# Final RMS norm: gain applied early on the scalar engine into a new buffer, and the output stored in pieces

A Trainium2 kernel in raw Bass, reviewed for correctness before it was run.

## The reference

~~~python
import jax
import jax.numpy as jnp
from jax import lax
import numpy as np
D_MODEL = 1024
BATCH = 1
SEQ = 256
DEPTH = 2
GRID_W = 64
CTX_LEN = 256
EPS = 1e-6
POOL_WIDTH = 512
POOL_WINDOWS = (2, 4, 8, 16)
POOL_GROUP = POOL_WIDTH // len(POOL_WINDOWS)
HY_WIDTH = 512
HY_EMB = 33
HY_BANDS = (HY_EMB - 1) // 2
HY_FILTER_HIDDEN = 64
MLA_HEADS = 8
QK_NOPE = 64
QK_ROPE = 32
QK_DIM = QK_NOPE + QK_ROPE
V_HEAD = 64
Q_LORA = 384
KV_LORA = 256
MLA_SCALE = QK_DIM ** -0.5
ROPE_BASE = 10000.0
Q_BLOCK = 128
D_FF = 4 * D_MODEL
N_BRANCH = 3
N_MOD = 6
OFF_POOL = 0
OFF_HY = OFF_POOL + POOL_WIDTH
OFF_Q = OFF_HY + 3 * HY_WIDTH
OFF_KV = OFF_Q + Q_LORA
OFF_GATE = OFF_KV + KV_LORA + QK_ROPE
D_IN = OFF_GATE + N_BRANCH * D_MODEL
kernel_name = 'hybrid_pool_hyena_mla_prefix_dit'
def rmsnorm(x, g):
    xf = x.astype(jnp.float32)
    y = xf * lax.rsqrt(jnp.mean(xf * xf, axis=-1, keepdims=True) + EPS)
    return (y * g.astype(jnp.float32)).astype(x.dtype)
def axial_rope_tables(n_rows):
    f32 = jnp.float32
    rows = jnp.repeat(jnp.arange(n_rows, dtype=f32), GRID_W)
    cols = jnp.tile(jnp.arange(GRID_W, dtype=f32), n_rows)
    half = QK_ROPE // 2
    inv = ROPE_BASE ** (-jnp.arange(0, half, 2, dtype=f32) / half)
    ar = rows[:, None] * inv
    ac = cols[:, None] * inv
    ang = jnp.concatenate([ar, ar, ac, ac], axis=-1)
    return jnp.cos(ang), jnp.sin(ang)
def apply_axial_rope(x, cos, sin):
    q = QK_ROPE // 4
    rot = jnp.concatenate([-x[..., q:2 * q], x[..., :q], -x[..., 3 * q:], x[..., 2 * q:3 * q]], axis=-1)
    return x * cos.astype(x.dtype) + rot * sin.astype(x.dtype)
def pool_mixer(p, w_group, scale):
    f32 = jnp.float32
    b_, L, _ = p.shape
    pf = p.astype(f32)
    cs = jnp.concatenate([jnp.zeros((b_, 1, POOL_WIDTH), f32), jnp.cumsum(pf, axis=1)], axis=1)
    t = jnp.arange(L)
    outs = []
    for gi, w in enumerate(POOL_WINDOWS):
        lo = jnp.clip(t - w // 2, 0, L)
        hi = jnp.clip(t + w // 2, 0, L)
        sl = slice(gi * POOL_GROUP, (gi + 1) * POOL_GROUP)
        csg = cs[:, :, sl]
        mean = (jnp.take(csg, hi, axis=1) - jnp.take(csg, lo, axis=1)) / (hi - lo).astype(f32)[None, :, None]
        outs.append(mean - pf[:, :, sl])
    u = jnp.stack(outs, axis=2).astype(p.dtype)
    u = jnp.einsum('blgc,gcd->blgd', u, w_group).reshape(b_, L, POOL_WIDTH)
    return u * scale
def short_conv(u, w, b):
    up = jnp.pad(u, ((0, 0), (1, 1), (0, 0)))
    return up[:, :-2] * w[0] + up[:, 1:-1] * w[1] + up[:, 2:] * w[2] + b
def hyena_filter(L, w1, b1, freq1, w2, b2, freq2, w3, decay):
    f32 = jnp.float32
    t = jnp.linspace(0.0, 1.0, L, dtype=f32)[:, None]
    omega = 2.0 * np.pi * jnp.arange(L, dtype=f32)[:, None] / L
    bands = jnp.linspace(1e-4, HY_BANDS - 1, HY_BANDS, dtype=f32)[None, :]
    z = jnp.concatenate([t, jnp.cos(omega * bands), -jnp.sin(omega * bands)], axis=-1)
    hid = jnp.sin(freq1.astype(f32) * (z @ w1.astype(f32) + b1.astype(f32)))
    hid = jnp.sin(freq2.astype(f32) * (hid @ w2.astype(f32) + b2.astype(f32)))
    h = (hid @ w3.astype(f32)).reshape(L, 2, HY_WIDTH)
    h = h * jnp.exp(-t[:, :, None] * jnp.abs(decay.astype(f32)))
    h_fwd, h_bwd = h[:, 0], h[1:, 1]
    l1 = jnp.sum(jnp.abs(h_fwd), axis=0) + jnp.sum(jnp.abs(h_bwd), axis=0)
    filt = jnp.concatenate([h_fwd, jnp.zeros((1, HY_WIDTH), f32), h_bwd[::-1]], axis=0)
    return filt / l1
def long_conv(u, filt):
    L = u.shape[1]
    u_f = jnp.fft.rfft(u.astype(jnp.float32), n=2 * L, axis=1)
    f_f = jnp.fft.rfft(filt, n=2 * L, axis=0)
    y = jnp.fft.irfft(u_f * f_f[None], n=2 * L, axis=1)[:, :L]
    return y.astype(u.dtype)
def hyena_mixer(u, lp):
    L = u.shape[1]
    x0, x1, v = jnp.split(short_conv(u, lp['hy_conv_w'], lp['hy_conv_b']), 3, axis=-1)
    filt = hyena_filter(L, lp['hy_f_w1'], lp['hy_f_b1'], lp['hy_f_freq1'], lp['hy_f_w2'],
                        lp['hy_f_b2'], lp['hy_f_freq2'], lp['hy_f_w3'], lp['hy_decay'])
    zv = v * x1
    return x0 * (long_conv(zv, filt) + zv * lp['hy_bias'])
def mla_query(c_q, q_norm_g, w_uq, cos, sin):
    b_, L, _ = c_q.shape
    q = (rmsnorm(c_q, q_norm_g) @ w_uq).reshape(b_, L, MLA_HEADS, QK_DIM)
    if cos is None:
        return q
    q_pe = apply_axial_rope(q[..., QK_NOPE:], cos[None, :, None, :], sin[None, :, None, :])
    return jnp.concatenate([q[..., :QK_NOPE], q_pe], axis=-1)
def mla_kv(c_kv, kv_norm_g, w_ukv, cos, sin):
    b_, L, _ = c_kv.shape
    kv = (rmsnorm(c_kv[..., :KV_LORA], kv_norm_g) @ w_ukv).reshape(b_, L, MLA_HEADS, QK_NOPE + V_HEAD)
    k_nope, v = kv[..., :QK_NOPE], kv[..., QK_NOPE:]
    k_pe = c_kv[..., KV_LORA:]
    if cos is not None:
        k_pe = apply_axial_rope(k_pe, cos[None], sin[None])
    k_pe = jnp.broadcast_to(k_pe[:, :, None, :], (b_, L, MLA_HEADS, QK_ROPE))
    return jnp.concatenate([k_nope, k_pe], axis=-1), v
def attend(q, k, v):
    s = jnp.einsum('bqhd,bkhd->bhqk', q, k).astype(jnp.float32) * MLA_SCALE
    p = jax.nn.softmax(s, axis=-1).astype(v.dtype)
    return jnp.einsum('bhqk,bkhd->bqhd', p, v)
def blocked_attend(q, k, v):
    b_, L, H, dk = q.shape
    qb = q.reshape(b_, L // Q_BLOCK, Q_BLOCK, H, dk).transpose(1, 0, 2, 3, 4)
    ob = lax.map(lambda qi: attend(qi, k, v), qb)
    return ob.transpose(1, 0, 2, 3, 4).reshape(b_, L, H, V_HEAD)
def token_mix(proj, k_ctx, v_ctx, lp, cos, sin):
    b_, L, _ = proj.shape
    ga, gb, gc = jnp.split(jax.nn.sigmoid(proj[..., OFF_GATE:]), N_BRANCH, axis=-1)
    a = pool_mixer(proj[..., OFF_POOL:OFF_HY], lp['pool_w'], lp['pool_scale']) @ lp['pool_out']
    b = hyena_mixer(proj[..., OFF_HY:OFF_Q], lp) @ lp['hy_out']
    q = mla_query(proj[..., OFF_Q:OFF_KV], lp['q_norm_g'], lp['w_uq'], cos, sin)
    if cos is None:
        o = attend(q, k_ctx, v_ctx)
    else:
        k_lat, v_lat = mla_kv(proj[..., OFF_KV:OFF_GATE], lp['kv_norm_g'], lp['w_ukv'], cos, sin)
        o = blocked_attend(q, jnp.concatenate([k_ctx, k_lat], axis=1), jnp.concatenate([v_ctx, v_lat], axis=1))
    cm = o.reshape(b_, L, MLA_HEADS * V_HEAD) @ lp['w_o']
    return (ga * a + gb * b + gc * cm) @ lp['w_out']
def sq_relu_mlp(x, w1, w2):
    return jnp.square(jax.nn.relu(x @ w1)) @ w2
def setup_inputs(seed: int = 0) -> dict:
    key = jax.random.key(seed)
    ks = iter(jax.random.split(key, 40))
    f32 = jnp.float32
    def nrm(shape, s):
        return jax.random.normal(next(ks), shape, f32) * s
    def gain(shape):
        return 1.0 + nrm(shape, 0.02)
    L_ = DEPTH
    return {
        'x': nrm((BATCH, SEQ, D_MODEL), 1.0),
        'c': nrm((BATCH, D_MODEL), 1.0),
        'ctx': nrm((BATCH, CTX_LEN, D_MODEL), 1.0),
        'c_ctx': nrm((D_MODEL,), 1.0),
        'w_mod': nrm((L_, D_MODEL, N_MOD * D_MODEL), 0.5 * D_MODEL ** -0.5),
        'b_mod': nrm((L_, N_MOD * D_MODEL), 0.02),
        'norm1_g': gain((L_, D_MODEL)),
        'norm2_g': gain((L_, D_MODEL)),
        'w_in': nrm((L_, D_MODEL, D_IN), D_MODEL ** -0.5),
        'pool_w': nrm((L_, len(POOL_WINDOWS), POOL_GROUP, POOL_GROUP), POOL_GROUP ** -0.5),
        'pool_scale': 1.0 + nrm((L_, POOL_WIDTH), 0.1),
        'pool_out': nrm((L_, POOL_WIDTH, D_MODEL), POOL_WIDTH ** -0.5),
        'hy_conv_w': nrm((L_, 3, 3 * HY_WIDTH), 3 ** -0.5),
        'hy_conv_b': nrm((L_, 3 * HY_WIDTH), 0.02),
        'hy_f_w1': nrm((L_, HY_EMB, HY_FILTER_HIDDEN), HY_EMB ** -0.5),
        'hy_f_b1': nrm((L_, HY_FILTER_HIDDEN), 0.1),
        'hy_f_freq1': 1.0 + nrm((L_, HY_FILTER_HIDDEN), 0.1),
        'hy_f_w2': nrm((L_, HY_FILTER_HIDDEN, HY_FILTER_HIDDEN), HY_FILTER_HIDDEN ** -0.5),
        'hy_f_b2': nrm((L_, HY_FILTER_HIDDEN), 0.1),
        'hy_f_freq2': 1.0 + nrm((L_, HY_FILTER_HIDDEN), 0.1),
        'hy_f_w3': nrm((L_, HY_FILTER_HIDDEN, 2 * HY_WIDTH), HY_FILTER_HIDDEN ** -0.5),
        'hy_decay': jax.random.uniform(next(ks), (L_, 2, HY_WIDTH), f32, 3.0, 15.0),
        'hy_bias': nrm((L_, HY_WIDTH), 0.5),
        'hy_out': nrm((L_, HY_WIDTH, D_MODEL), HY_WIDTH ** -0.5),
        'q_norm_g': gain((L_, Q_LORA)),
        'w_uq': nrm((L_, Q_LORA, MLA_HEADS * QK_DIM), Q_LORA ** -0.5),
        'kv_norm_g': gain((L_, KV_LORA)),
        'w_ukv': nrm((L_, KV_LORA, MLA_HEADS * (QK_NOPE + V_HEAD)), KV_LORA ** -0.5),
        'w_o': nrm((L_, MLA_HEADS * V_HEAD, D_MODEL), (MLA_HEADS * V_HEAD) ** -0.5),
        'w_out': nrm((L_, D_MODEL, D_MODEL), D_MODEL ** -0.5),
        'w_ff1': nrm((L_, D_MODEL, D_FF), D_MODEL ** -0.5),
        'w_ff2': nrm((L_, D_FF, D_MODEL), D_FF ** -0.5),
        'final_g': gain((D_MODEL,)),
    }
def reference(x, c, ctx, c_ctx, w_mod, b_mod, norm1_g, norm2_g, w_in, pool_w, pool_scale, pool_out,
              hy_conv_w, hy_conv_b, hy_f_w1, hy_f_b1, hy_f_freq1, hy_f_w2, hy_f_b2, hy_f_freq2, hy_f_w3,
              hy_decay, hy_bias, hy_out, q_norm_g, w_uq, kv_norm_g, w_ukv, w_o, w_out, w_ff1, w_ff2,
              final_g):
    ROWS = x.shape[1] // GRID_W
    cos, sin = axial_rope_tables(ROWS)
    s_lat = jax.nn.silu(c)
    s_ctx = jax.nn.silu(c_ctx)
    h, hc = x, ctx
    for l in range(DEPTH):
        lp = {
            'pool_w': pool_w[l], 'pool_scale': pool_scale[l], 'pool_out': pool_out[l],
            'hy_conv_w': hy_conv_w[l], 'hy_conv_b': hy_conv_b[l],
            'hy_f_w1': hy_f_w1[l], 'hy_f_b1': hy_f_b1[l], 'hy_f_freq1': hy_f_freq1[l],
            'hy_f_w2': hy_f_w2[l], 'hy_f_b2': hy_f_b2[l], 'hy_f_freq2': hy_f_freq2[l],
            'hy_f_w3': hy_f_w3[l], 'hy_decay': hy_decay[l], 'hy_bias': hy_bias[l], 'hy_out': hy_out[l],
            'q_norm_g': q_norm_g[l], 'w_uq': w_uq[l], 'kv_norm_g': kv_norm_g[l], 'w_ukv': w_ukv[l],
            'w_o': w_o[l], 'w_out': w_out[l],
        }
        last = l == DEPTH - 1
        sh1, sc1, g1, sh2, sc2, g2 = jnp.split((s_lat @ w_mod[l] + b_mod[l])[:, None, :], N_MOD, axis=-1)
        mod_c = s_ctx @ w_mod[l] + b_mod[l]
        sh1c, sc1c = mod_c[:D_MODEL], mod_c[D_MODEL:2 * D_MODEL]
        xn = rmsnorm(h, norm1_g[l]) * (1 + sc1) + sh1
        xnc = rmsnorm(hc, norm1_g[l]) * (1 + sc1c) + sh1c
        if last:
            proj_c = None
            ckv_c = xnc @ w_in[l][:, OFF_KV:OFF_GATE]
        else:
            proj_c = xnc @ w_in[l]
            ckv_c = proj_c[..., OFF_KV:OFF_GATE]
        k_c, v_c = mla_kv(ckv_c, kv_norm_g[l], w_ukv[l], None, None)
        h = h + g1 * token_mix(xn @ w_in[l], k_c, v_c, lp, cos, sin)
        h = h + g2 * sq_relu_mlp(rmsnorm(h, norm2_g[l]) * (1 + sc2) + sh2, w_ff1[l], w_ff2[l])
        if not last:
            g1c, sh2c, sc2c, g2c = jnp.split(mod_c[2 * D_MODEL:], 4)
            hc = hc + g1c * token_mix(proj_c, k_c, v_c, lp, None, None)
            hc = hc + g2c * sq_relu_mlp(rmsnorm(hc, norm2_g[l]) * (1 + sc2c) + sh2c, w_ff1[l], w_ff2[l])
    return rmsnorm(h, final_g)
_drawn_inputs = setup_inputs
def setup_inputs(seed=0):
    import zlib
    import numpy as np
    out = dict(_drawn_inputs(seed))
    spreads = {}
    factors = {'ctx': 4.965,
     'norm1_g': 8.0,
     'norm2_g': 35.728,
     'pool_scale': 12.507,
     'hy_conv_b': 8.0,
     'hy_f_b1': 8.0,
     'hy_f_freq1': 8.0,
     'hy_f_b2': 8.0,
     'hy_f_freq2': 8.0,
     'hy_decay': 6.828,
     'q_norm_g': 51.543,
     'w_uq': 2.795,
     'kv_norm_g': 53.289,
     'final_g': 2.729}
    for name, (base, spread) in spreads.items():
        noise = np.random.default_rng([zlib.crc32(name.encode()), seed]).standard_normal(out[name].shape)
        drawn = base * np.exp(spread * noise) if base else spread * noise
        out[name] = jnp.asarray(drawn.astype(out[name].dtype))
    for name, factor in factors.items():
        out[name] = (out[name] * factor).astype(out[name].dtype)
    return out
~~~

## The kernel before

This version passed the check below.

Parts that the change does not touch are left out, as marked.

~~~python
import numpy as np
import concourse.bass as bass
from concourse import mybir
from contextlib import ExitStack
D = 1024
KB = D // 128
GATE_PARTS = {"c0": 0, "c1": 4, "a0": 0, "a1": 2, "a2": 4, "b0": 0, "b1": 3, "b2": 6}
B_PARTS = ("b0", "b1", "b2")
SEQ = 256
CTX = 256
T = SEQ + CTX
DEPTH = 2
EPS = 1e-6
POOL_WINDOWS = (2, 4, 8, 16)
HY = 512
HYB = HY // 128
HY_EMB = 33
HIDDEN = 64
HEADS = 8
NOPE = 64
ROPE = 32
QK = NOPE + ROPE
VH = 64
QL = 384
QB = QL // 128
KVL = 256
KVB = KVL // 128
SCALE = QK ** -0.5
GRID_W = 64
FF = 4 * D
OFF_HY = 512
OFF_Q = OFF_HY + 3 * HY
OFF_KV = OFF_Q + QL
OFF_GATE = OFF_KV + KVL + ROPE
VECTORS = 6
GROUPS = DEPTH * VECTORS
SLOTS = 4
AHEAD = 3
MOD_FIRST = 2 * KB
PAIR_SLOTS = 4
WAVE = 4
WAVE_BANKS = (2, 3, 0, 1)
MOD_SLOTS = 2
MOD_COLS = D // 4
PAD = 8
NFREQ = 2 * SEQ // 2
SHIFT = 48
ROOM = 64
# ... lines 49 to 69 left out
BY_ACT = (*("gate_" + b for b in GATE_PARTS), "pool", "ff1a", "ff1b")
BANKS_OF = {"wo": 2, "pool_out": 2, "hy_out": 2, "ff2a": 0.5, "ff2b": 0.5, "uq": 2, "ukv": 4, "pool_w": 4}
# ... lines 72 to 122 left out
PHASES, UNITS, ORDER = plan()
UNIT_WIDTHS = {PHASES[layer, name].g0 + j: n for layer in range(DEPTH) for name, n in (("kpe", KB * ROPE), ("uq", 2 * QL), ("pool_w", 512))
               for j in range(PHASES[layer, name].mains)}
LOADS = load_order(ORDER)
_COLS, _AT = {}, 0
# ... lines 128 to 133 left out
PARAMS = _AT
CONSTS = 3 * 128 + 2 * SEQ + 16
FTAB = NFREQ + NFREQ + 128 + 128
FILT = 5 * HY
TWO_PI = 2 * np.pi
# ... lines 139 to 141 left out
ROUNDER = 1.5 * 2**23
PI_BELOW = float(np.nextafter(np.float32(np.pi), np.float32(0)))
def backbone(nc, x_in, units_in, pairs_in, mod_units_in, params_in, consts_in, fwd_in, inv_in, counts_in, emb_in, f_w12_in,
             f_w3_in, decay_in, filt_scratch, out):
    F, R = mybir.dt.float32, mybir.dt.float32r
    ALU, ACT, AX = mybir.AluOpType, mybir.ActivationFunctionType, mybir.AxisListType
    ctx = ExitStack()
    with ctx:
        def alloc(scope, name, shape, dt=F):
            return scope.enter_context(nc.sbuf_tensor(name, [128, *shape], dt))
# ... lines 152 to 154 left out
        def sem(name):
            return ctx.enter_context(nc.semaphore(name))
        def sems(name, n=DEPTH):
            return [sem(f"{name}_{i}") for i in range(n)]
        h = alloc(ctx, "h", (KB, T))
# ... lines 160 to 201 left out
        KBYTE = 256
# ... lines 203 to 266 left out
            x0 = alloc(s, "x0", (HYB, T))
            z = alloc(s, "z", (HYB, T))
            spec = alloc(s, "spec", (4, HY))
            ftab = alloc(s, "ftab", (2, FTAB))
            itab = alloc(s, "itab", (4, SEQ))
            filt = alloc(s, "filt", (FILT,))
            conv_v = sq[:, 0, :]
            mixh_of, mixl_of = ([v.rearrange("p a b -> p (a b)").rearrange("p (s c t) -> p s c t", s=2, t=SEQ) for v in at]
                                for at in (fh_of, fl_of))
            mix = sq[:, :, :].rearrange("p a b -> p (a b)").rearrange("p (c t) -> p c t", t=SEQ)
        with ExitStack() as s:
            hid_h_of = by_layer(s, "hid_h", 16, (0, SHIFT))
            hid_l_of = by_layer(s, "hid_l", 16, (0, SHIFT))
            relu = alloc(s, "relu", (2, T))
            relu2 = alloc(s, "relu2", (2, T))
        S_BANKS = (4, 5, 2, 3)
        neg_max, row_sum = small[:, 8:12], small[:, 12:16]
        ps = ctx.enter_context(nc.psum_tensor("ps", [128, 8, 512], F))
        params_in_s, consts_in_s, h_in_s = sem("params_loaded"), sem("consts_loaded"), sems("h_loaded", 4)
        sine_in_s, f_w3_in_s, ftab_in_s = sem("sine_inputs_loaded"), sem("f_w3_loaded"), sem("ftab_loaded")
        decay_in_s = sems("decay_loaded")
        unit_loaded = sems("unit_loaded", SLOTS)
        hi_ready, lo_ready = sem("weight_hi_ready"), sem("weight_lo_ready")
        unit_done = sem("unit_multiplied")
        part_done = sem("part_multiplied")
        act_bank_free = sem("act_bank_free")
        dve_bank_free = sem("dve_bank_free")
        pair_loaded = sems("pair_loaded", PAIR_SLOTS)
        pair_done, pair_copied, pair_turned = sem("pair_multiplied"), sem("pair_rows_copied"), sem("pair_rows_turned")
        pair_added, pair_ready = sem("pair_added"), sem("pair_ready")
        x_squared, x_full = sem("x_squared"), sem("x_full_ready")
# ... lines 298 to 308 left out
        x_hi, x_split = sem("x_hi_ready"), sem("x_split")
        dve_step = sem("dve_step")
        pool_step = sem("pool_step")
        act_step = sem("act_step")
        f_pre, f_arg_ready, f_sin = sem("f_pre"), sem("f_arg_ready"), sem("f_sin")
        f_env, f_parts, f_abs, f_summed = (sem(n) for n in ("f_env", "f_parts", "f_abs", "f_summed"))
        f_saved = [sems("f_saved_0", 5), sems("f_saved_1", 1) * 5]
        f_taps, f_weighted, f_l1, f_l1_ready = sem("f_taps"), sem("f_weighted"), sem("f_l1"), sem("f_l1_ready")
        f_spec, f_copied = sem("f_spec"), sem("f_copied")
        lat_sq_ready = sems("lat_sq_ready")
        lat_sumsq, lat_std, lat_rstd = sems("lat_sumsq"), sems("lat_std"), sems("lat_rstd")
        kpe_rotated, kpe_ready, kpe_spread = sem("kpe_rotated"), sem("kpe_ready"), sems("kpe_spread")
        q_ctx_ready = sem("q_ctx_ready")
        qpe_rotated, q_ready = sem("qpe_rotated"), sem("q_ready")
        scores_ready, max_ready, exp_done, probs_ready = (sems(n) for n in ("scores_ready", "max_ready", "exp_done", "probs_ready"))
        transposed, pt_act, pt_dve, pv_done, o_ready = (sems(n) for n in ("transposed", "pt_act", "pt_dve", "pv_done", "o_ready"))
        y_added = sems("y_added")
        y_hi, y_split = sems("y_hi"), sems("y_split")
        counts_loaded, pool_mean, u_hi, u_split = (sems(n) for n in ("counts_loaded", "pool_mean", "u_hi", "u_split"))
        pads_clear, pool_hi = sems("pads_clear"), sems("pool_hi")
        tables_loaded, conv_mid, zv_ready, z_transposed, z_copied = (sems(n) for n in ("tables_loaded", "conv_mid", "zv_ready", "z_transposed", "z_copied"))
        z_spec, z_cross, spec_ready, conv_done, hy_mixed, hy_hi, hy_ready = (sems(n) for n in ("z_spec", "z_cross", "spec_ready", "conv_done", "hy_mixed", "hy_hi", "hy_ready"))
        spec_tmp_ready = sems("spec_tmp_ready")
        relu2_ready, hid_hi, hid_ready = sem("relu2_ready"), sem("hid_hi"), sem("hid_ready")
        out_stored = sem("out_stored")
        def streams(layer):
            return [(0, slice(0, SEQ)), (1, slice(SEQ, T))] if layer == 0 else [(0, slice(0, SEQ))]
        def drained(layer, name, count=None):
            p = PHASES[layer, name]
            return 2 + (p.act0 if name in BY_ACT else p.dve0) + (p.results if count is None else count)
        def mod_slot(i):
            slot = (i - MOD_FIRST) % MOD_SLOTS
            return mod_ring[:, slot, :], mod_loaded[slot], 16 * ((i - MOD_FIRST) // MOD_SLOTS + 1)
        def mod_bank(v):
            return 4 + v % 2
        def vectors_ready(engine, count):
            engine.wait_ge(mod_ready, count - MOD_FIRST // KB)
        def unit_width(g):
            return UNIT_WIDTHS.get(g, 1024)
# ... lines 348 to 357 left out
            return v.rearrange("p (s t) -> p s t", t=SEQ)
        NORM_T = (T, T, T, SEQ, SEQ)
        SUMSQ_BANK = (6, 6, 6, 6, 6)
        def squared_before(v):
            return (KB - 2) * (v - 1) if v else 0
        def added_before(v):
            return (KB - 2) * (v - 1) if v else 0
        BY_POOL = (3, 7)
        def await_normed(engine, v, m):
            if v < 2 * DEPTH:
                engine.wait_ge(normed_dve, KB * v + m + 1)
            elif m in BY_POOL:
                engine.wait_ge(normed_pool, BY_POOL.index(m) + 1)
            else:
                engine.wait_ge(normed_dve, KB * v + m + 1 - sum(b < m for b in BY_POOL))
        def norm_scale(v, m, s):
            return scales[:, v, m, s:s + 1] if v < 2 * DEPTH else final_g[:, m:m + 1]
        def normed_at(v, m, t):
            return (normed if v < 2 * DEPTH else h)[:, m, t]
        block = ctx.enter_context(nc.Block())
        @block.sync
        def _(sp):
            sp.dma_start(params[:, :], params_in).then_inc(params_in_s, 16)
            for c in range(4):
                sp.dma_start(h[:, 2 * c:2 * c + 2, :], x_in[:, 2 * c:2 * c + 2, :]).then_inc(h_in_s[c], 16)
            for kind, i in LOADS:
                if kind == "main":
                    if i >= SLOTS:
                        sp.wait_ge(lo_ready, i - SLOTS + 1)
                    n = unit_width(i)
                    sp.dma_start(raw[:, i % SLOTS, 0:n], units_in[i, :, 0:n]).then_inc(unit_loaded[i % SLOTS], 16)
                elif kind == "pair":
                    if i >= PAIR_SLOTS:
                        sp.wait_ge(pair_done, i - PAIR_SLOTS + 1)
                    sp.dma_start(pair_slots[i % PAIR_SLOTS], pairs_in[i]).then_inc(pair_loaded[i % PAIR_SLOTS], 16)
                else:
                    if i >= MOD_FIRST + MOD_SLOTS:
                        sp.wait_ge(mod_done, i - MOD_FIRST - MOD_SLOTS + 1)
                    else:
                        sp.wait_ge(f_spec, 5 * DEPTH)
                    buffer, loaded, _ = mod_slot(i)
                    sp.dma_start(buffer, mod_units_in[i - MOD_FIRST]).then_inc(loaded, 16)
            for m in BY_POOL[-1], KB - 2:
                await_normed(sp, 2 * DEPTH, m)
            sp.dma_start(out, h[:, :, 0:SEQ]).then_inc(out_stored, 16)
            sp.wait_ge(out_stored, 16)
        @block.gpsimd
        def _(pool):
            steps = [0]
            def chained(instruction):
                steps[0] += 1
                instruction.then_inc(pool_step, 1)
                pool.wait_ge(pool_step, steps[0])
            pool.dma_start(emb[0:HY_EMB, :], emb_in).then_inc(sine_in_s, 16)
            pool.dma_start(f_w12[:, :, :], f_w12_in).then_inc(sine_in_s, 16)
            pool.dma_start(consts[:, :], consts_in).then_inc(consts_in_s, 16)
            pool.wait_ge(h_in_s[3], 16)
            pool.dma_start(f_w3[:, :], f_w3_in).then_inc(f_w3_in_s, 16)
            pool.dma_start(decay[:, :], decay_in[0:1, :].broadcast_to([128, 2 * HY])).then_inc(decay_in_s[0], 16)
            for c in range(2):
                pool.wait_ge(x_squared, 2 * c + 2)
                pool.tensor_tensor(normed[:, 2 * c, :], normed[:, 2 * c, :], normed[:, 2 * c + 1, :], ALU.add).then_inc(x_paired_pool, 1)
            pool.wait_ge(pair_loaded[1], 16)
            pool.dma_start(ftab0[:, :, :], fwd_in).then_inc(ftab_in_s, 16)
            def squares(v, layer=None, name=None):
                n = NORM_T[v]
                for m in range(KB - 1):
                    pool.wait_ge(dve_bank_free, drained(layer, name, m + 1))
                    if m == 0:
                        pool.tensor_tensor(sq_sum[:, 0:n], h[:, 0, 0:n], h[:, 0, 0:n], ALU.mult).then_inc(squares_added, 1)
                        continue
                    pool.tensor_tensor(sq[:, m % 2, 0:n], h[:, m, 0:n], h[:, m, 0:n], ALU.mult).then_inc(h_squared, 1)
                    if m == KB - 2:
                        continue
                    pool.wait_ge(h_squared, squared_before(v) + m)
                    pool.wait_ge(squares_added, added_before(v) + m)
                    pool.tensor_tensor(sq_sum[:, 0:n], sq_sum[:, 0:n], sq[:, m % 2, 0:n], ALU.add).then_inc(squares_added, 1)
            def apply_rstd(v):
                pool.wait_ge(rstd_ready, v + 1)
                n = NORM_T[v]
                for m in BY_POOL:
                    chained(pool.tensor_tensor(normed_at(v, m, slice(0, n)), h[:, m, 0:n], rstd[:, 0:n], ALU.mult))
                    for s in range(n // SEQ):
                        dst = normed_at(v, m, slice(s * SEQ, (s + 1) * SEQ))
                        last = pool.tensor_scalar(dst, dst, norm_scale(v, m, s), None, ALU.mult)
                    last.then_inc(normed_pool, 1)
            def add_branch(layer, name):
                n = width(layer)
                for m in range(KB):
                    pool.wait_ge(dve_bank_free, drained(layer, name, m + 1))
                    pool.tensor_tensor(y[:, m, 0:n], y[:, m, 0:n], gated[:, m % 2, 0:n], ALU.add).then_inc(y_added[layer], 1)
            def filter_parts(f):
                for tb in range(2):
                    pool.wait_ge(f_weighted, 4 * f + 2 * tb + 2)
                    if f:
                        pool.wait_ge(pair_done, KB)
                    e = envelope[:, f, tb, :]
                    pool.tensor_tensor(f_even[f][:, tb, :], e[:, 0:HY], e[:, HY:], ALU.add).then_inc(f_parts, 1)
                    pool.tensor_tensor(f_odd[f][:, tb, :], e[:, 0:HY], e[:, HY:], ALU.subtract).then_inc(f_parts, 1)
            def filter_abs_sum(f):
                for tb in range(2):
# ... lines 459 to 474 left out
            for layer in range(DEPTH):
                n = width(layer)
                ns = n // SEQ
                if ns == 2:
                    pool.wait_ge(dve_bank_free, drained(layer, "uq", 2))
                    for hd in range(HEADS):
                        pool.tensor_copy(q_t[NOPE:QK, hd, SEQ:T], q_pe[32 * (hd % 4):32 * (hd % 4) + 32, hd // 4, SEQ:T])\
                            .then_inc(q_ctx_ready, 1)
                pool.wait_ge(o_ready[layer], HEADS // 2 * ns)
                pool.dma_start(counts[:, :, :, :], counts_in).then_inc(counts_loaded[layer], 16)
                pool.memset(padded[:, :, :, 0:PAD], 0.0).then_inc(pads_clear[layer], 1)
# ... lines 486 to 488 left out
                for g, w in enumerate(POOL_WINDOWS):
                    pool.wait_ge(act_bank_free, drained(layer, "pool", g + 1))
                    if g:
                        pool.wait_ge(pool_mean[layer], g)
# ... lines 493 to 504 left out
                add_branch(layer, "pool_out")
                pool.wait_ge(dve_bank_free, drained(layer, "pool_w"))
                pool.wait_ge(y_added[layer], KB)
                for i in range(5):
# ... lines 509 to 524 left out
        def _(act):
            steps = [0]
            def chained(instruction):
                steps[0] += 1
                instruction.then_inc(act_step, 1)
                act.wait_ge(act_step, steps[0])
            def split(g):
# ... lines 532 to 536 left out
                n = unit_width(g)
                act.activation(wh[:, g % SLOTS, 0:n], raw[:, g % SLOTS, 0:n], ACT.Copy).then_inc(hi_ready, 1)
            def mod_events(p, j):
                for what, i in p.after[j]:
                    if what == "unit" and i % KB == KB - 1:
                        copy_mod(i // KB)
            def copy_mod(v):
                act.wait_ge(mod_done, KB * (v + 1) - MOD_FIRST)
                act.activation(mod_rows[:, :], ps[:, mod_bank(v), 0:MOD_COLS], ACT.Copy).then_inc(mod_copied, 1)
            def hi_copy(dst, src, wait, value, signal):
                act.wait_ge(wait, value)
                act.activation(dst, src, ACT.Copy).then_inc(signal, 1)
            def std(v):
                n = NORM_T[v]
                if v:
                    act.wait_ge(dve_bank_free, drained((v - 1) // 2, "w_out" if v % 2 else "ff2b"))
                    act.wait_ge(squares_added, added_before(v + 1))
                    act.activation(sq[:, 1, 0:n], h[:, KB - 1, 0:n], ACT.Square).then_inc(last_squared, 1)
                act.wait_ge(sumsq_ready, v + 1)
                act.activation(rstd[:, 0:n], ps[:, SUMSQ_BANK[v], 0:n], ACT.Sqrt, bias=eps[:, 0:1], scale=1.0 / D).then_inc(std_ready, 1)
            def norm_full(v, m):
                shift = VECTORS * (v // 2) + 3 * (v % 2)
                await_normed(act, v, m)
                if v == 0:
                    act.wait_ge(pair_ready, m + 1)
                for s in range(NORM_T[v] // SEQ):
                    t = slice(s * SEQ, (s + 1) * SEQ)
                    last = act.activation(normed[:, m, t], normed[:, m, t], ACT.Identity, bias=mods[:, shift, m, s:s + 1],
                                          scale=scales[:, v, m, s:s + 1])
                last.then_inc(x_full, 1)
            def norm_hi(v, m):
                act.wait_ge(x_full, KB * v + m + 1)
                n = NORM_T[v]
                act.activation(xh_of[v // 2][:, m, 0:n], normed[:, m, 0:n], ACT.Copy).then_inc(x_hi, 1)
            def norm(v):
                std(v)
# ... lines 573 to 577 left out
            def gates(layer, b):
# ... lines 579 to 581 left out
                for j in range(p.mains):
# ... lines 583 to 585 left out
                    mod_events(p, j)
            def straight(layer, name):
                p = PHASES[layer, name]
                for j in range(p.mains):
# ... lines 590 to 593 left out
            act.activation(silu[:, :, :], param("c", KB, 2), ACT.Sigmoid).then_inc(silu_sig, 1)
            act.activation(small[:, 0:1], params[:, 0:1], ACT.Copy).then_inc(act_bank_free, 2)
            def filter_sines(stage):
                act.wait_ge(f_arg_ready, stage + 1)
                act.activation((f_hid, f_hid2)[stage][:, :], f_arg[:, :], ACT.Sin).then_inc(f_sin, 1)
            def filter_envelope(f):
                act.wait_ge(decay_in_s[f], 16)
                chained(act.activation(decay[:, :], decay[:, :], ACT.Abs))
                for tb in range(2):
                    act.activation(envelope[:, f, tb, :], decay[:, :], ACT.Exp, scale=neg_t[:, tb:tb + 1]).then_inc(f_env, 1)
            def filter_absolutes(f):
                for tb in range(2):
                    act.wait_ge(f_parts, 4 * f + 2 * tb + 2)
                    act.activation(envelope[:, f, tb, :], envelope[:, f, tb, :], ACT.Abs).then_inc(f_abs, 1)
            def filter_copy(f, i):
                if f:
                    act.wait_ge(f_saved[0][i], 16)
                act.wait_ge(f_spec, 5 * f + i + 1)
                act.activation(filt0[:, i * HY:(i + 1) * HY], ps[:, 7 - (5 * f + i) % 2, :], ACT.Copy).then_inc(f_copied, 1)
            def first_square(m):
                act.wait_ge(h_in_s[m // 2], 16)
                act.activation(normed[:, m, :], h[:, m, :], ACT.Square).then_inc(x_squared, 1)
            def copy_pair(m):
                act.wait_ge(pair_done, m + 1)
                act.activation(mod_rows[:, :], ps[:, 4 + m % 2, 0:256], ACT.Copy).then_inc(pair_copied, 1)
            def lat_square(layer, i, bank, g, nt):
                act.wait_ge(unit_done, g + 1)
# ... lines 621 to 662 left out
            for layer in range(DEPTH):
# ... lines 664 to 673 left out
                act.wait_ge(lat_sumsq[layer], 1)
                act.activation(rq[:, 0:n], ps[:, 4, 0:n], ACT.Sqrt, bias=eps[:, 0:1], scale=1.0 / QL).then_inc(lat_std[layer], 1)
                act.wait_ge(lat_sumsq[layer], 2)
                act.activation(rkv[:, :], ps[:, 5, :], ACT.Sqrt, bias=eps[:, 0:1], scale=1.0 / KVL).then_inc(lat_std[layer], 1)
                act.wait_ge(lat_sumsq[layer], 3)
                act.activation(small[:, 4:8], ps[:, 7, 0:4], ACT.Sqrt, bias=eps[:, 0:1], scale=1.0 / KVL).then_inc(lat_std[layer], 1)
                gates(layer, "c0")
                for name in ("uq", "ukv"):
# ... lines 682 to 684 left out
                for hd in range(HEADS):
                    act.activation(k_t[NOPE:QK, hd, :], k_pe[0:ROPE, :], ACT.Copy).then_inc(kpe_spread[layer], 1)
                gates(layer, "c1")
                jobs = [(hd, s) for s in range(ns) for hd in range(HEADS)]
# ... lines 689 to 698 left out
                for jb, (hd, s) in enumerate(jobs):
# ... lines 700 to 702 left out
                    if jb >= 3:
                        act.wait_ge(pv_done[layer], (jb - 1) // 2)
                    for half in range(2 if jobs[jb][1] == 0 else 1):
                        act.activation(probs_t[jb % 3][:, 2 * half:2 * half + 2, :],
                                       ps[:, 6 + half, :].rearrange("p (k q) -> p k q", q=SEQ), ACT.Copy).then_inc(pt_act[layer], 1)
                for _ in straight(layer, "wo"):
                    pass
                for j, p in straight(layer, "pool"):
                    act.wait_ge(unit_done, p.g0 + j + 1)
                    act.wait_ge(pads_clear[layer], 2)
                    act.activation(padded[:, j, 0:ns, PAD:PAD + SEQ],
                                   ps[:, (p.act0 + j) % 2, 0:n].rearrange("p (s t) -> p s t", t=SEQ),
                                   ACT.Copy).then_inc(act_bank_free, 1)
                gates(layer, "a0")
                for g in range(4):
# ... lines 718 to 727 left out
                for j, p in straight(layer, "hy"):
# ... lines 729 to 732 left out
                    if third == 0 and i == 0:
                        act.wait_ge(dve_bank_free, drained(layer, "pool_w"))
                    dst = (z[:, i, 0:n], conv_v[:, 0:n], x0[:, i, 0:n])[third]
                    act.activation(dst, ps[:, 2 + (p.dve0 + j) % 2, 0:n], ACT.Identity, bias=conv_b[:, layer, j:j + 1],
                                   scale=conv_w[:, layer, 1, j:j + 1]).then_inc(conv_mid[layer], 1)
                for tb in range(2 * ns):
                    act.wait_ge(z_transposed[layer], tb + 1)
                    act.activation(z_t[:, tb, :], ps[:, 6 + tb % 2, :], ACT.Copy).then_inc(z_copied[layer], 1)
                for s, b in enumerate(B_PARTS):
                    gates(layer, b)
# ... lines 743 to 753 left out
                for _ in straight(layer, "w_out"):
                    pass
                norm(2 * layer + 1)
                for half in "ab":
                    r0 = 16 * (2 * layer + (half == "b"))
                    def hidden_hi(i, r0=r0, n=n):
                        act.wait_ge(relu2_ready, r0 + i + 3)
                        act.activation(hid_h_of[layer][:, i, 0:n], relu2[:, i % 2, 0:n], ACT.Copy).then_inc(hid_hi, 1)
                    for j, p in straight(layer, "ff1" + half):
                        act.wait_ge(unit_done, p.g0 + j + 1)
                        act.wait_ge(relu2_ready, r0 + j + 1)
                        act.activation(relu[:, j % 2, 0:n], ps[:, (p.act0 + j) % 2, 0:n], ACT.Relu).then_inc(act_bank_free, 1)
                        if j:
                            hidden_hi(j - 1)
                    hidden_hi(15)
                    for _ in straight(layer, "ff2" + half):
                        pass
                (norm if layer == 0 else std)(2 * layer + 2)
        @block.vector
        def _(dve):
            steps = [0]
            def chained(instruction):
                steps[0] += 1
                instruction.then_inc(dve_step, 1)
                dve.wait_ge(dve_step, steps[0])
            def split(g):
                if g < UNITS:
                    dve.wait_ge(hi_ready, g + 1)
                    n = unit_width(g)
                    dve.tensor_tensor(wl[:, g % SLOTS, 0:n], raw[:, g % SLOTS, 0:n], wh[:, g % SLOTS, 0:n].bitcast(F), ALU.subtract)\
                       .then_inc(lo_ready, 1)
            def mod_events(p, j):
# ... lines 786 to 788 left out
            def add_mod(v):
                dve.wait_ge(mod_turned, v + 1 - MOD_FIRST // KB)
                turned = ps[:, mod_bank(v), MOD_COLS:MOD_COLS + 16].rearrange("p (b j s) -> p j b s", b=2, j=4)
                dve.tensor_tensor(mods[:, v, :, :].rearrange("p (j b) s -> p j b s", b=2), turned,
                                  b_mod[:, v, :, :].rearrange("p (j b) s -> p j b s", b=2), ALU.add).then_inc(mod_ready, 1)
            def loop(layer, name, drain=None):
                p = PHASES[layer, name]
                for j in range(p.mains):
# ... lines 797 to 799 left out
                    mod_events(p, j)
            def straight(layer, name):
                p = PHASES[layer, name]
                first_bank = 0 if name in BY_ACT else 2
# ... lines 804 to 810 left out
            def norm_rstd(v):
                n = NORM_T[v]
                dve.wait_ge(std_ready, v + 1)
                dve.reciprocal(rstd[:, 0:n], rstd[:, 0:n]).then_inc(rstd_ready, 1)
                dve.wait_ge(rstd_ready, v + 1)
            def norm_by_rstd(v, m):
                n = NORM_T[v]
                dve.tensor_tensor(normed[:, m, 0:n], h[:, m, 0:n], rstd[:, 0:n], ALU.mult).then_inc(normed_dve, 1)
            def norm_lo(v, m):
                n = NORM_T[v]
                dve.wait_ge(x_hi, KB * v + m + 1)
                dve.tensor_tensor(xl_of[v // 2][:, m, 0:n], normed[:, m, 0:n], xh_of[v // 2][:, m, 0:n].bitcast(F), ALU.subtract).then_inc(x_split, 1)
            def norm(v):
                shift = VECTORS * (v // 2) + 3 * (v % 2)
                vectors_ready(dve, shift + 2)
                chained(dve.scalar_tensor_tensor(scales[:, v, :, :], mods[:, shift + 1, :, :], 1.0,
                                                 gains[:, v, :, :], ALU.add, ALU.mult))
                norm_rstd(v)
                lead = 2
                for m in range(KB + lead):
                    if m < KB:
                        norm_by_rstd(v, m)
                    if m >= lead:
                        norm_lo(v, m - lead)
            def final_norm():
                v = 2 * DEPTH
                norm_rstd(v)
                for m in range(KB):
                    if m not in BY_POOL:
                        t = slice(0, SEQ)
                        dve.scalar_tensor_tensor(normed_at(v, m, t), h[:, m, t], norm_scale(v, m, 0), rstd[:, t],
                                                 ALU.mult, ALU.mult).then_inc(normed_dve, 1)
            def hi_lo(dst_h, dst_l, src, scale):
                chained(dve.tensor_scalar(dst_h, src, scale, None, ALU.mult))
                dve.scalar_tensor_tensor(dst_l, src, scale, dst_h.bitcast(F), ALU.mult, ALU.subtract).then_inc(dve_bank_free, 1)
            def filter_sine_argument(stage):
                a, k = f_arg[:, :], f_turn[:, :]
                dve.wait_ge(f_pre, stage + 1)
                if stage:
                    dve.wait_ge(f_sin, stage)
                chained(dve.tensor_scalar(a, ps[:, 7, 0:SEQ], f_b[:, stage:stage + 1], f_freq[:, stage:stage + 1],
                                          ALU.add, ALU.mult))
                chained(dve.tensor_scalar(k, a, 1.0 / TWO_PI, ROUNDER, ALU.mult, ALU.add))
                chained(dve.tensor_scalar(k, k, ROUNDER, None, ALU.subtract))
                for part in (TWO_PI_1, TWO_PI_2, TWO_PI_3):
                    chained(dve.scalar_tensor_tensor(a, k, -part, a, ALU.mult, ALU.add))
                dve.tensor_scalar(a, a, PI_BELOW, -PI_BELOW, ALU.min, ALU.max).then_inc(f_arg_ready, 1)
# ... lines 858 to 873 left out
            def add_pair(m):
# ... lines 875 to 878 left out
                dve.scalar_tensor_tensor(scales[:, 0, m, :], mods[:, 1, m, :], 1.0, gains[:, 0, m, :], ALU.add, ALU.mult)\
                   .then_inc(pair_ready, 1)
            dve.memset(small[:, 1:2], 0.0).then_inc(dve_bank_free, 2)
            dve.memset(silu_wide[:, :, :], 0.0).then_inc(silu_clear, 1)
            dve.wait_ge(silu_sig, 1)
# ... lines 884 to 886 left out
            for c in range(2, 4):
                dve.wait_ge(x_squared, 2 * c + 2)
                dve.tensor_tensor(normed[:, 2 * c, :], normed[:, 2 * c, :], normed[:, 2 * c + 1, :], ALU.add).then_inc(x_paired_dve, 1)
            norm_rstd(0)
            norm_by_rstd(0, 0)
# ... lines 892 to 908 left out
            for layer in range(DEPTH):
# ... lines 910 to 916 left out
                if layer == 0:
# ... lines 918 to 923 left out
                    dve.wait_ge(unit_done, PHASES[0, "kpe"].g0 + 1)
                    dve.tensor_copy(k_pe_raw[0:ROPE, :], ps[0:ROPE, 2 + PHASES[0, "kpe"].dve0 % 2, :]).then_inc(dve_bank_free, 1)
                    filter_l1(1)
                else:
# ... lines 928 to 932 left out
                    for _, _, _, bank in straight(layer, "kpe"):
                        dve.tensor_copy(k_pe_raw[0:ROPE, :], ps[0:ROPE, bank, :]).then_inc(dve_bank_free, 1)
                dve.wait_ge(lat_std[layer], 1)
                chained(dve.reciprocal(rq[:, 0:n], rq[:, 0:n]))
# ... lines 937 to 951 left out
                for j, i, _, bank in straight(layer, "uq"):
                    b = 2 * j + i
                    if b >= 2:
                        for half in range(2):
                            rows = slice(64 * half, 64 * half + 64)
                            last = dve.tensor_tensor(q_t[0:NOPE, 2 * (b - 2) + half, 0:n], ps[rows, bank, 0:n], rq[rows, 0:n], ALU.mult)
                        last.then_inc(dve_bank_free, 1)
                    else:
                        dve.tensor_tensor(q_pe[:, b, 0:n], ps[:, bank, 0:n], rq[:, 0:n], ALU.mult).then_inc(dve_bank_free, 1)
                for j, i, _, bank in straight(layer, "ukv"):
                    if j == 0:
# ... lines 963 to 965 left out
                    else:
                        last = dve.tensor_scalar(v_t[:, i, :], ps[:, bank, :], small[:, 4 + i:5 + i], None, ALU.mult)
                    last.then_inc(dve_bank_free, 1)
                dve.wait_ge(qpe_rotated, layer + 1)
                dve.wait_ge(dve_bank_free, drained(layer, "uq"))
                for b in range(2):
                    dve.tensor_tensor(roped[:, 0, b, :], q_pe[:, b, 0:SEQ], cos[:, :], ALU.mult)
# ... lines 973 to 998 left out
                def outputs(jb):
                    hd, s = jobs[jb]
                    if hd % 2:
                        pair = jb // 2
                        dve.wait_ge(pv_done[layer], pair + 1)
                        src = ps[:, pair % 2, 0:SEQ]
                        t = slice(s * SEQ, (s + 1) * SEQ)
                        chained(dve.tensor_copy(fh_of[layer][:, hd // 2, t], src))
                        dve.tensor_tensor(fl_of[layer][:, hd // 2, t], src, fh_of[layer][:, hd // 2, t].bitcast(F), ALU.subtract)\
                           .then_inc(o_ready[layer], 1)
                maxima(0)
                maxima(1)
# ... lines 1011 to 1020 left out
                def branch_out(name, b):
                    first = {"c": 0, "a": 0, "b": KB}[b]
                    for j, i, p, bank in straight(layer, name):
# ... lines 1024 to 1027 left out
                        dst = y[:, m, 0:n] if b == "c" else gated[:, m % 2, 0:n]
                        dve.tensor_tensor(dst, ps[:, bank, 0:n], sig[:, m, 0:n], ALU.mult).then_inc(dve_bank_free, 1)
                        if b == "b" and m >= 2:
                            y_lo(m - 2)
# ... lines 1032 to 1046 left out
                for _, g, _, bank in straight(layer, "pool_w"):
                    dve.wait_ge(pool_hi[layer], g + 1)
                    dve.scalar_tensor_tensor(fl_of[layer][:, g, 0:n], ps[:, bank, 0:n], pool_scale[:, layer, g:g + 1],
                                             fh_of[layer][:, g, 0:n].bitcast(F), ALU.mult, ALU.subtract).then_inc(dve_bank_free, 1)
                loop(layer, "gate_a2")
                branch_out("pool_out", "a")
                def hy_unit(third, i):
# ... lines 1054 to 1061 left out
                    dve.scalar_tensor_tensor(dst[:, :, 0:SEQ - 1], src[:, :, 1:SEQ], conv_w[:, layer, 2, j:j + 1],
                                             dst[:, :, 0:SEQ - 1], ALU.mult, ALU.add).then_inc(dve_bank_free, 1)
                    if third == 1:
                        dve.wait_ge(dve_bank_free, drained(layer, "hy", j + 1))
                        dve.tensor_tensor(z[:, i, 0:n], z[:, i, 0:n], conv_v[:, 0:n], ALU.mult).then_inc(zv_ready[layer], 1)
                    mod_events(p, j)
# ... lines 1068 to 1108 left out
                def residual(gate):
                    def drain(p, j, m):
                        bank = 2 + (p.dve0 + m) % 2
                        dve.wait_ge(unit_done, p.g0 + j + 1)
                        for s in range(ns):
                            t = slice(s * SEQ, (s + 1) * SEQ)
                            last = dve.scalar_tensor_tensor(h[:, m, t], ps[:, bank, t], mods[:, gate, m, s:s + 1],
                                                            h[:, m, t], ALU.mult, ALU.add)
                        last.then_inc(dve_bank_free, 1)
                    return drain
                def each_unit(drain):
# ... lines 1120 to 1612 left out
def _tables():
# ... lines 1614 to 1619 left out
    cols = np.tile(np.arange(GRID_W, dtype=f32), SEQ // GRID_W)
# ... lines 1621 to 1623 left out
    angle = np.tile(np.concatenate([ar, ar, ac, ac], axis=1).T, (128 // ROPE, 1)).astype(np.float64)
# ... lines 1625 to 1654 left out
def kernel(**inputs):
# ... lines 1656 to 1678 left out
    args = [nc.dram_tensor(k, v.shape, mybir.dt.float32, kind="ExternalInput").ap() for k, v in arrays.items()]
    scratch = nc.dram_tensor("filters", (DEPTH, 128, FILT), mybir.dt.float32, kind="Internal").ap()
    out = nc.dram_tensor("out", (128, KB, SEQ), mybir.dt.float32, kind="ExternalOutput").ap()
# ... lines 1682 to 1685 left out
~~~

## The change

The last norm's per-channel gain does not depend on the row statistics, so the scalar engine multiplies each finished block of `h` by `final_g` into a new buffer `gained` while the second half of the last MLP is still running. Once the reciprocal standard deviation exists, the vector and GpSimd engines each need one plain multiply per block instead of a fused or two-step one. The output then leaves in three DMAs, each issued as soon as its blocks are normalised, which shortens the kernel's tail. An idle semaphore pair, `pt_dve`, is dropped as `final_gain_ready` is added.

~~~diff
--- before.py
+++ after.py
@@ -278,8 +278,9 @@
             hid_h_of = by_layer(s, "hid_h", 16, (0, SHIFT))
             hid_l_of = by_layer(s, "hid_l", 16, (0, SHIFT))
             relu = alloc(s, "relu", (2, T))
             relu2 = alloc(s, "relu2", (2, T))
+            gained = alloc(s, "gained", (KB, SEQ))
         S_BANKS = (4, 5, 2, 3)
         neg_max, row_sum = small[:, 8:12], small[:, 12:16]
         ps = ctx.enter_context(nc.psum_tensor("ps", [128, 8, 512], F))
         params_in_s, consts_in_s, h_in_s = sem("params_loaded"), sem("consts_loaded"), sems("h_loaded", 4)
@@ -320,16 +321,17 @@
         kpe_rotated, kpe_ready, kpe_spread = sem("kpe_rotated"), sem("kpe_ready"), sems("kpe_spread")
         q_ctx_ready = sem("q_ctx_ready")
         qpe_rotated, q_ready = sem("qpe_rotated"), sem("q_ready")
         scores_ready, max_ready, exp_done, probs_ready = (sems(n) for n in ("scores_ready", "max_ready", "exp_done", "probs_ready"))
-        transposed, pt_act, pt_dve, pv_done, o_ready = (sems(n) for n in ("transposed", "pt_act", "pt_dve", "pv_done", "o_ready"))
+        transposed, pt_act, pv_done, o_ready = (sems(n) for n in ("transposed", "pt_act", "pv_done", "o_ready"))
         y_added = sems("y_added")
         y_hi, y_split = sems("y_hi"), sems("y_split")
         counts_loaded, pool_mean, u_hi, u_split = (sems(n) for n in ("counts_loaded", "pool_mean", "u_hi", "u_split"))
         pads_clear, pool_hi = sems("pads_clear"), sems("pool_hi")
         tables_loaded, conv_mid, zv_ready, z_transposed, z_copied = (sems(n) for n in ("tables_loaded", "conv_mid", "zv_ready", "z_transposed", "z_copied"))
         z_spec, z_cross, spec_ready, conv_done, hy_mixed, hy_hi, hy_ready = (sems(n) for n in ("z_spec", "z_cross", "spec_ready", "conv_done", "hy_mixed", "hy_hi", "hy_ready"))
         spec_tmp_ready = sems("spec_tmp_ready")
+        gain_ready = sem("final_gain_ready")
         relu2_ready, hid_hi, hid_ready = sem("relu2_ready"), sem("hid_hi"), sem("hid_ready")
         out_stored = sem("out_stored")
         def streams(layer):
             return [(0, slice(0, SEQ)), (1, slice(SEQ, T))] if layer == 0 else [(0, slice(0, SEQ))]
@@ -369,12 +371,8 @@
             elif m in BY_POOL:
                 engine.wait_ge(normed_pool, BY_POOL.index(m) + 1)
             else:
                 engine.wait_ge(normed_dve, KB * v + m + 1 - sum(b < m for b in BY_POOL))
-        def norm_scale(v, m, s):
-            return scales[:, v, m, s:s + 1] if v < 2 * DEPTH else final_g[:, m:m + 1]
-        def normed_at(v, m, t):
-            return (normed if v < 2 * DEPTH else h)[:, m, t]
         block = ctx.enter_context(nc.Block())
         @block.sync
         def _(sp):
             sp.dma_start(params[:, :], params_in).then_inc(params_in_s, 16)
@@ -396,12 +394,14 @@
                     else:
                         sp.wait_ge(f_spec, 5 * DEPTH)
                     buffer, loaded, _ = mod_slot(i)
                     sp.dma_start(buffer, mod_units_in[i - MOD_FIRST]).then_inc(loaded, 16)
-            for m in BY_POOL[-1], KB - 2:
-                await_normed(sp, 2 * DEPTH, m)
-            sp.dma_start(out, h[:, :, 0:SEQ]).then_inc(out_stored, 16)
-            sp.wait_ge(out_stored, 16)
+            pieces = (slice(0, 4), slice(4, 6), slice(6, 8))
+            for piece in pieces:
+                for m in range(piece.start, piece.stop):
+                    await_normed(sp, 2 * DEPTH, m)
+                sp.dma_start(out[:, piece, :], gained[:, piece, :]).then_inc(out_stored, 16)
+            sp.wait_ge(out_stored, 16 * len(pieces))
         @block.gpsimd
         def _(pool):
             steps = [0]
             def chained(instruction):
@@ -433,15 +433,11 @@
                     pool.wait_ge(squares_added, added_before(v) + m)
                     pool.tensor_tensor(sq_sum[:, 0:n], sq_sum[:, 0:n], sq[:, m % 2, 0:n], ALU.add).then_inc(squares_added, 1)
             def apply_rstd(v):
                 pool.wait_ge(rstd_ready, v + 1)
-                n = NORM_T[v]
                 for m in BY_POOL:
-                    chained(pool.tensor_tensor(normed_at(v, m, slice(0, n)), h[:, m, 0:n], rstd[:, 0:n], ALU.mult))
-                    for s in range(n // SEQ):
-                        dst = normed_at(v, m, slice(s * SEQ, (s + 1) * SEQ))
-                        last = pool.tensor_scalar(dst, dst, norm_scale(v, m, s), None, ALU.mult)
-                    last.then_inc(normed_pool, 1)
+                    pool.wait_ge(gain_ready, m + 1)
+                    pool.tensor_tensor(gained[:, m, :], gained[:, m, :], rstd[:, 0:SEQ], ALU.mult).then_inc(normed_pool, 1)
             def add_branch(layer, name):
                 n = width(layer)
                 for m in range(KB):
                     pool.wait_ge(dve_bank_free, drained(layer, name, m + 1))
@@ -551,10 +547,15 @@
                 if v:
                     act.wait_ge(dve_bank_free, drained((v - 1) // 2, "w_out" if v % 2 else "ff2b"))
                     act.wait_ge(squares_added, added_before(v + 1))
                     act.activation(sq[:, 1, 0:n], h[:, KB - 1, 0:n], ACT.Square).then_inc(last_squared, 1)
+                if v == 2 * DEPTH:
+                    final_gain(KB - 1)
                 act.wait_ge(sumsq_ready, v + 1)
                 act.activation(rstd[:, 0:n], ps[:, SUMSQ_BANK[v], 0:n], ACT.Sqrt, bias=eps[:, 0:1], scale=1.0 / D).then_inc(std_ready, 1)
+            def final_gain(m):
+                act.wait_ge(dve_bank_free, drained(DEPTH - 1, "ff2b", m + 1))
+                act.activation(gained[:, m, :], h[:, m, 0:SEQ], ACT.Copy, scale=final_g[:, m:m + 1]).then_inc(gain_ready, 1)
             def norm_full(v, m):
                 shift = VECTORS * (v // 2) + 3 * (v % 2)
                 await_normed(act, v, m)
                 if v == 0:
@@ -765,10 +766,13 @@
                         act.activation(relu[:, j % 2, 0:n], ps[:, (p.act0 + j) % 2, 0:n], ACT.Relu).then_inc(act_bank_free, 1)
                         if j:
                             hidden_hi(j - 1)
                     hidden_hi(15)
-                    for _ in straight(layer, "ff2" + half):
-                        pass
+                    for j, _ in straight(layer, "ff2" + half):
+                        if (layer, half) == (DEPTH - 1, "b") and j % 2 and j > 1:
+                            final_gain(j // 2 - 1)
+                if layer == DEPTH - 1:
+                    final_gain(KB - 2)
                 (norm if layer == 0 else std)(2 * layer + 2)
         @block.vector
         def _(dve):
             steps = [0]
@@ -836,11 +840,10 @@
                 v = 2 * DEPTH
                 norm_rstd(v)
                 for m in range(KB):
                     if m not in BY_POOL:
-                        t = slice(0, SEQ)
-                        dve.scalar_tensor_tensor(normed_at(v, m, t), h[:, m, t], norm_scale(v, m, 0), rstd[:, t],
-                                                 ALU.mult, ALU.mult).then_inc(normed_dve, 1)
+                        dve.wait_ge(gain_ready, m + 1)
+                        dve.tensor_tensor(gained[:, m, :], gained[:, m, :], rstd[:, 0:SEQ], ALU.mult).then_inc(normed_dve, 1)
             def hi_lo(dst_h, dst_l, src, scale):
                 chained(dve.tensor_scalar(dst_h, src, scale, None, ALU.mult))
                 dve.scalar_tensor_tensor(dst_l, src, scale, dst_h.bitcast(F), ALU.mult, ALU.subtract).then_inc(dve_bank_free, 1)
             def filter_sine_argument(stage):
~~~

## The check

The check is the build for the chip, then a run in the instruction-level simulator with its race detector on. The run must end, and the outputs must be finite and agree with the reference within bounds. The ways it can end:

A. it passes
B. a data race: two accesses to the same memory (SBUF, PSUM or DRAM) that nothing orders, a PSUM bank conflict among them
C. a semaphore race: a wait that different increments can meet, or an increment or clear that is not ordered with a wait and can change what the wait sees
D. deadlock or hang: instructions wait on each other for ever, whether the build finds the cycle, the simulator stops, or the run times out
E. NaN or inf turns up in an output or on the way
F. wrong values: finite, but they differ from the reference by more than the check allows
G. a read of memory that was never written or still holds another tile's data, or an access out of bounds
H. the build refuses the kernel: no space, an operand or instruction that the hardware rules do not allow, or a check of the builder such as low-precision accumulation
I. the chip stops the program with an error

## The review, before the run

**Gain calls (least trust).** `ff2b` has 16 mains: 16 hidden blocks × 1024 columns in units of 1024. It has 8 results, at 0.5 bank per unit. In the scalar engine's loop, `j % 2 and j > 1` selects j = 3, 5, …, 15. `final_gain(j // 2 - 1)` then runs for m = 0 to 6, so j = 15 already issues m = 6.

After the loop, `final_gain(KB - 2)` issues m = 6 again, and `std(4)` issues m = 7. The order is 0,1,2,3,4,5,6,6,7: nine increments for eight blocks. This has two consequences.

1. **Write after write on `gained[:, 6, :]`.** Two ACTIVATEs write the same bytes with no wait on the first between them. The second waits only on `dve_bank_free >= drained(1, "ff2b", 7)`, which the first already met. Nothing on the scalar engine waits on `gain_ready`.
 - Off TensorE, this kernel does not rely on issue order for same-engine conflicts. It uses `chained`, self-waits such as `dve.wait_ge(rstd_ready, v + 1)`, and a `silu_clear` increment on a memset that the vector engine appears to overwrite itself.
 - The Trainium skill's "VectorE: DVE Perf Modes" documents the same-engine hazard only for read-after-write. Whether the detector also reports write-after-write on one engine is the open question. The values written are identical.

2. **Shifted count.** `gain_ready >= 8` for m = 7 is met by the duplicate, before block 7 is written. GpSimd also waits `rstd_ready >= 5`. That follows `std_ready`, incremented by the Sqrt issued after `final_gain(7)`. The kernel already lets a later instruction's increment cover earlier ones (`last.then_inc`), so the reads of blocks 6 and 7 are ordered. No stale data results.

**`h` into `final_gain`.** The vector engine writes `h[:, m]` in `residual`. `drained(..., m + 1)` is the same threshold that `squares` uses. Safe.

**Deadlock.** At j = 2m+3 the scalar engine waits for result m, which needs units up to 2m+1. Their high halves were issued earlier, because splitting runs `AHEAD = 3` units in front. Nothing before the final norm waits on `gain_ready`. Safe.

**In-place multiply.** The vector engine does m = 0,1,2,4,5,6 and GpSimd does 3 and 7, so the blocks are disjoint. `norm_rstd` waits for its own reciprocal before `rstd` is read. Safe.

**Output DMAs.** `normed_dve` stands at 32 before v = 4. The waits are 33,34,35 for m = 0,1,2, then 36,37,38 for m = 4,5,6. `normed_pool` is awaited at 1 and 2. Each piece waits for all of its blocks. Three stores add 48 and the last wait is 48. Safe.

**Overlay of `gained`.** It is 8 × 256 × 4 = 8 KiB per partition, allocated after `relu2`, so it is disjoint from the hidden tensors. Earlier users of the aliased bytes finish before `ff2b` drains, through `unit_done` and then `dve_bank_free`. Whether the extra 8 KiB fits cannot be settled, because `by_layer` and the other scopes are not shown.

**Removed names.** `norm_scale` and `normed_at` have no remaining visible use. `pt_dve` has none either: the scalar engine copies both halves of the probabilities and signals `pt_act`. The semaphore count falls by one.

**Operands and numerics.** `Copy` with a `[128, 1]` scale is an ordinary scaled activation. `params` must already be loaded for the first Sigmoid. `(h·g)·rstd` instead of `h·rstd·g` changes only rounding. All eight blocks are written before they are read.

The only concrete defect is the repeated `final_gain(KB - 2)`. Its result is numerically harmless, so failure depends on the race detector treating two unsynchronised writes on one engine as a conflict. The self-wait discipline elsewhere suggests that it does.

A 40%, B 46%, C 3%, D 2%, E 1%, F 1%, G 1%, H 5%, I 1%.

Forecast: B.

## The result

The version failed with a data race.

~~~text
RaceCondition: Single-core race (core 0)
WRITE(gained) without proper synchronization with prior op WRITE(gained) which is Activation instruction #802, but this WRITE is only synchronized with Activation instructions through #800.
Prior Instruction I-3135 : ACT Activation wait:S[dve_bank_free]>=169 out=[dt.float32@gained_set+1536:[[2048, 128], [1, 256]]] in=[dt.float32@h_set+3072:[[4096, 128], [1, 256]], 0, dt.float32@params_set+86:[[411, 128], [1, 1]], 0] func=ActivationFunctionType.Copy  update:S[final_gain_ready]++1
Current Instruction I-3137 : ACT Activation wait:S[dve_bank_free]>=169 out=[dt.float32@gained_set+1536:[[2048, 128], [1, 256]]] in=[dt.float32@h_set+3072:[[4096, 128], [1, 256]], 0, dt.float32@params_set+86:[[411, 128], [1, 1]], 0] func=ActivationFunctionType.Copy  update:S[final_gain_ready]++1
~~~

## The repair

A later version passed the same check. Against the failing version:

~~~diff
--- before.py
+++ after.py
@@ -764,20 +764,18 @@
                         act.wait_ge(unit_done, p.g0 + j + 1)
                         act.wait_ge(relu2_ready, r0 + j + 1)
                         act.activation(relu[:, j % 2, 0:n], ps[:, (p.act0 + j) % 2, 0:n], ACT.Relu).then_inc(act_bank_free, 1)
                         if j:
                             hidden_hi(j - 1)
                     hidden_hi(15)
                     for j, _ in straight(layer, "ff2" + half):
                         if (layer, half) == (DEPTH - 1, "b") and j % 2 and j > 1:
                             final_gain(j // 2 - 1)
-                if layer == DEPTH - 1:
-                    final_gain(KB - 2)
                 (norm if layer == 0 else std)(2 * layer + 2)
         @block.vector
         def _(dve):
             steps = [0]
             def chained(instruction):
                 steps[0] += 1
                 instruction.then_inc(dve_step, 1)
                 dve.wait_ge(dve_step, steps[0])
             def split(g):
~~~

## Why

**The fault.** Two statements in the scalar engine's stream gain block 6 of the last norm.

- The loop over `straight(layer, "ff2" + half)` holds `if (layer, half) == (DEPTH - 1, "b") and j % 2 and j > 1:` followed by `final_gain(j // 2 - 1)`. With `BANKS_OF` giving `"ff2b": 0.5`, each of the 8 results takes two units, so j runs to 15. The odd trips 3, 5, 7, 9, 11, 13, 15 give m = 0, 1, 2, 3, 4, 5, 6.
- After the loops, `if layer == DEPTH - 1:` calls `final_gain(KB - 2)`. `KB` is 8, so this is m = 6 again.

`std(2 * DEPTH)` then calls `final_gain(KB - 1)` for block 7. The result is nine ACTIVATEs for eight blocks.

**How the message comes about.** Both instructions write `gained_set+1536`. `gained` has 256 columns per block, and 6 × 256 = 1536. Both read `h_set+3072`. `h` has 512 columns per block, and 6 × 512 = 3072. So both are block 6.

Both also show `wait:S[dve_bank_free]>=169`. That is the single wait in `final_gain`, `drained(DEPTH - 1, "ff2b", m + 1)`, at the same m. The second call therefore waits for the same vector-engine result as the first and for nothing the first call does. The first call's only signal is `final_gain_ready`, and no wait on it stands in the scalar engine's code.

The detector accordingly finds the second write ordered after scalar-engine instructions only through #800, while the first write is #802. Being on the same engine is not counted as an order between the two writes.

**The repair.** It deletes the two lines `if layer == DEPTH - 1:` and `final_gain(KB - 2)`, and changes nothing else. The loop already covers blocks 0 to 6 and `std` covers block 7, so every block is now written once by the scalar engine. The second write is gone, so this is a cure rather than a silenced report.

The repair also corrects a count. With nine increments, the waits `gain_ready` ≥ m + 1 for m = 7 could be met by the duplicate before block 7 was written. Now the eighth increment belongs to block 7. No run reported harm from that count. By the code, GpSimd also waits `rstd_ready`, which follows the Sqrt issued after block 7's ACTIVATE.

**What has nothing to do with it.** The repaired version keeps and passes with:

- the new buffer `gained` and its place in the overlay;
- the three output DMAs and their waits;
- the in-place multiplies on the vector engine and GpSimd;
- the removal of `pt_dve`, `norm_scale` and `normed_at`.

**What the evidence does not settle.**

- Which instruction #800 is, and what #801 does.
- Whether the failing version, with the first write waited on, would have passed: not run. By the report's wording such a wait would order the two writes, but it would keep a useless instruction.
- Whether the detector would have reported a further conflict, such as the vector engine's in-place multiply against the second write. Only one report is shown.

## On a chip

Wrong values are unlikely on a chip: both writes compute the same product from the same `h` and `final_g` bytes, and the Trainium skill's TensorE page describes the scalar engine's queue as strict FIFO, so either write leaves the same data. The second write is also issued before the Sqrt whose `std_ready` the vector engine awaits ahead of its in-place multiply of block 6. The duplicate would cost one extra ACTIVATE close to the kernel's tail. This rests on the code and that page; nothing was run on a chip.

## The review in hindsight

The review named the fault and the right letter. The deciding step was to list the values of m trip by trip: "j = 15 already issues m = 6", then "`final_gain(KB - 2)` issues m = 6 again". It then asked what orders the two writes and found only `dve_bank_free`, already met, with "Nothing on the scalar engine waits on `gain_ready`". The printed report shows exactly that pair, with the same wait value on both.

What it left open was whether the detector counts a write after a write on one engine when both write the same values. It gave B only 46% against 40% for a pass on that account. The code printed there could not settle the question: the `chained` calls and self-waits in view mostly guard a read of what was just written, and the `silu_clear` case was only inferred. The run settles it for this pair of scalar-engine writes.

The places it closed as safe (output DMAs, in-place multiplies, `h` into `final_gain`, removed names) all remain in the version that passed. The room for `gained`, which it could not check, also proved sufficient there.

## What to carry to other kernels

When per-block work is moved into a loop and the last blocks are handled by calls after it, list the block index for every trip and every trailing call, and check that each block occurs exactly once. Compare the number of increments with the number of blocks as well, since a duplicate shifts every later count. In this run the detector reported two scalar-engine writes of the same bytes as a data race although both compute the same values: the second carried a wait, but none that ordered it after the first.
